# A change to a kernel

A Trainium2 kernel in Tile. Each change is traced through the code before it is run; then its result is given, and at the end why.

## The inputs

From the reference program:

~~~python
D_MODEL = 1024
BATCH = 1
SEQ = 512
DEPTH = 1
MEM_LEN = 256
MIX_WIDTH = D_MODEL
GDN_HEADS = 4
GDN_HEAD_DIM = 128
GDN_WIDTH = GDN_HEADS * GDN_HEAD_DIM
CFM_WIDTH = MIX_WIDTH - GDN_WIDTH
GDN_SHORT_CONV = 4
CHUNK = 64
CFM_KERNEL = 31
XATTN_HEADS = 4
XATTN_HEAD_DIM = D_MODEL // XATTN_HEADS
D_FF = 2816
FFN_CONV = 3
EPS = 1e-6
IN_COLS = 4 * GDN_WIDTH + 2 * GDN_HEADS + 2 * CFM_WIDTH
DEPTH_2 = 2
N_A_LAYERS = DEPTH_2 // 2
N_B_LAYERS = DEPTH_2 - N_A_LAYERS
RET_HEADS = 4
RET_QK_DIM = 256
RET_V_DIM = 512
RET_WIDTH = RET_HEADS * RET_V_DIM
RET_QK_WIDTH = RET_HEADS * RET_QK_DIM
RET_CHUNK = 128
ROPE_BASE = 10000.0
SB_HEADS = 8
SB_QK_DIM = 128
SB_V_DIM = 256
SB_QK_WIDTH = SB_HEADS * SB_QK_DIM
SB_WIDTH = SB_HEADS * SB_V_DIM
SB_BLOCK = 128
_drawn_inputs = setup_inputs
def setup_inputs(seed=0):
    out = dict(first_inputs(seed))
    for name, value in second_inputs(seed + 1).items():
        if name != "x":
            out[name + "_2"] = value
    return out
def setup_inputs(seed=0):
    import zlib
    import numpy as np
    out = dict(_drawn_inputs(seed))
    spreads = {}
    factors = {'cfm_ln_b': 3.114,
     'ffn_conv_b': 2.749,
     'ret_norm_post_2': 5.823,
     'kv_norm_2': 6.609,
     'sb_norm_pre_2': 6.175,
     'sb_norm_post_2': 6.991}
    for name, (base, spread) in spreads.items():
        noise = np.random.default_rng([zlib.crc32(name.encode()), seed]).standard_normal(out[name].shape)
        drawn = base * np.exp(spread * noise) if base else spread * noise
        out[name] = __import__('jax').numpy.asarray(drawn.astype(out[name].dtype))
    for name, factor in factors.items():
        out[name] = (out[name] * factor).astype(out[name].dtype)
    return out
~~~

## The kernel

This version passes the check below. Parts that the changes do not touch are left out, as marked.

~~~python
import math
from collections import deque
from contextlib import ExitStack
import numpy as np
import concourse.bass as bass
import concourse.tile as tile
from concourse import mybir
F32 = mybir.dt.float32
F32R = mybir.dt.float32r
I32 = mybir.dt.int32
AF = mybir.ActivationFunctionType
ALU = mybir.AluOpType
PSUM = bass.MemoryType.PSUM
P = 128
T = 512
NTB = 4
D = 1024
NKB = 8
EPS = 1e-6
MEM = 256
GH = 4
FF = 2816
NFF = FF // P
RSQRT_MAGIC_NEG = 1597463007 - 2147483648
_COLS = {}
# ... lines 26 to 31 left out
NCOL = _ncol
_KCOLS = {}
# ... lines 34 to 38 left out
NKC = _nk
# ... lines 40 to 42 left out
    def put(n, a):
        k[:, _KCOLS[n][0]:_KCOLS[n][1]] = a
# ... lines 45 to 67 left out
def lay_a(w, starts):
    K = w.shape[0]
    return np.ascontiguousarray(np.stack(
        [w[:, s:s + P].reshape(K // P, P, P).transpose(1, 0, 2).reshape(P, K) for s in starts]))
def lay_b(w, order):
    return np.ascontiguousarray(np.stack(
        [w[kg * 256:kg * 256 + 256, c:c + 512].reshape(2, P, 512).transpose(1, 0, 2).reshape(P, 1024)
         for kg, c in order]))
def lay_all(inp):
    f = {n: np.asarray(a) for n, a in inp.items()}
    col = lambda v: v.reshape(-1, P).T
    w_in = f["w_in"][0]
    o = {}
# ... lines 81 to 106 left out
    o["r_vg"] = lay_b(rw, [(k, b + h * 512) for h in range(4) for b in (2048, 4096) for k in range(4)])
    o["r_out"] = lay_b(f["ret_w_out_2"][0], [(2 * h + k, c) for h in range(4) for k in range(2) for c in (0, 512)])
    kv, sw = f["w_kv_2"], f["sb_w_in_2"][0]
    qk = []
# ... lines 111 to 114 left out
    o["s_v"] = lay_b(kv, [(k, 1024 + p * 512) for p in range(4) for k in range(4)])
    o["s_out"] = lay_b(f["sb_w_out_2"][0], [(2 * p + k, c) for p in range(4) for k in range(2) for c in (0, 512)])
    cols = {
        "convw": f["gdn_conv_w"][0].reshape(4, 12, P).transpose(2, 1, 0).reshape(P, 48),
        "gnorm": col(f["gdn_norm_g"][0]),
        "cfmw": f["cfm_dw_w"][0].reshape(31, 4, P).transpose(2, 1, 0).reshape(P, 124),
        "cfmb": col(f["cfm_dw_b"][0]), "lng": col(f["cfm_ln_g"][0]), "lnb": col(f["cfm_ln_b"][0]),
        "fcw": f["ffn_conv_w"][0].reshape(3, 44, P).transpose(2, 1, 0).reshape(P, 132),
        "fcb": col(f["ffn_conv_b"][0]), "kvn": col(f["kv_norm_2"]), "sbn": col(f["sb_norm_pre_2"][0]),
        "g0": col(f["norm_g"][0, 0]), "g2": col(f["norm_g"][0, 2]), "g4": col(f["norm_g"][0, 4]),
        "memg": col(f["mem_norm_g"][0]), "retg": col(f["ret_norm_pre_2"][0]),
        "alog": np.broadcast_to(f["gdn_a_log"][0], (P, 4)), "dtb": np.broadcast_to(f["gdn_dt_bias"][0], (P, 4)),
    }
# ... lines 128 to 130 left out
class Fill:
    def __init__(self):
        self.q = deque()
        self.cost = None
    def add(self, g):
        self.q.append(g)
    def take(self, us):
        while us > 0 and self.q:
            if self.cost is None:
                self.cost = next(self.q[0])
            us -= self.cost
            self.cost = next(self.q[0], None)
            if self.cost is None:
                self.q.popleft()
    def drain(self):
        self.take(1e9)
def run(g):
    for _ in g:
        pass
def block_kernel(ctx, tc, i, out, upto=5):
    nc = tc.nc
    PE, ACT, DVE, GP = nc.tensor, nc.scalar, nc.vector, nc.gpsimd
    ctx.enter_context(tc.manual_schedule(engines={mybir.EngineType.PE, mybir.EngineType.Activation, mybir.EngineType.DVE}))
    const = ctx.enter_context(tc.tile_pool(name="const", bufs=1))
    wp = ctx.enter_context(tc.tile_pool(name="w", bufs=1))
    xp = ctx.enter_context(tc.tile_pool(name="x", bufs=1))
    up = ctx.enter_context(tc.tile_pool(name="u", bufs=1))
    sp = ctx.enter_context(tc.tile_pool(name="s", bufs=1))
    pp = ctx.enter_context(tc.tile_pool(name="ps", bufs=1, space=PSUM))
    NU, NW, NRAW, FI = 44, 6, 3, 1
    NC = {1: 40, 2: 16, 4: 16, 6: 4, 8: 8, 16: 4}
    def U(shape=(P, 512), dt=F32, name="u"):
        return up.tile(list(shape), dt, tag="u", bufs=NU, name=name)
    def UR(name, n=512):
        return U((P, n), F32R, name + "h"), U((P, n), F32R, name + "l")
    def H4(name):
        return up.tile([P, D], F32, tag="h", bufs=4, name=name)
    def ACC(name="acc"):
        return pp.tile([P, 512], F32, tag="acc", bufs=5, name=name)
    def AUX(name="aux", shape=(P, 512)):
        return pp.tile(list(shape), F32, tag="aux", bufs=3, name=name)
    def col(shape, name="c"):
        return sp.tile(list(shape), F32, tag="c%d" % int(np.prod(shape[1:])), bufs=NC[int(np.prod(shape[1:]))], name=name)
    cols = const.tile([P, NCOL], F32, name="cols")
    kc = const.tile([P, NKC], F32, name="kc")
    eps = const.tile([P, 1], F32, name="eps")
    GP.memset(eps, EPS)
    def load_h(engs):
        h = [H4("h%d" % tb) for tb in range(NTB)]
        for tb in range(NTB):
            engs[tb].dma_start(h[tb], i["x"][tb * P:(tb + 1) * P, :])
        return h
    def C(n, k=None):
        a, b = _COLS[n]
        return cols[:, a:b] if k is None else cols[:, a + k:a + k + 1]
    def K(n, a0=0, a1=None):
        a, b = _KCOLS[n]
        return kc[:, a + a0:(b if a1 is None else a + a1)]
    ident = K("ident")
    V = {}
    def f32(ap):
        return ap.bitcast(F32) if ap.dtype != F32 else ap
    class Two:
        def __init__(self, tiles, n):
            self.n, self.t = n, [a.rearrange("p (k c) -> p k c", k=n) for a in tiles]
        def __getitem__(self, d):
            return self.t[d[1] // self.n][d[0], d[1] % self.n, d[2]]
    class Stream:
        def __init__(self):
            self.todo, self.raw, self.ready = deque(), deque(), deque()
        def add(self, srcs, view, scale=None):
            for s in srcs:
                self.todo.append((s, view, scale))
        def load(self, n=NRAW):
            while self.todo and len(self.raw) < n:
                src, view, scale = self.todo.popleft()
                raw = wp.tile([P, 1024], F32, tag="raw", bufs=NRAW, name="raw")
                nc.sync.dma_start(raw, src)
                self.raw.append((raw, view, scale))
        def prep(self, n, spare=False):
            while len(self.ready) < n and (self.raw or self.todo):
                self.load(1)
                raw, view, scale = self.raw.popleft()
                if spare:
                    hi, lo = ([U(dt=F32R, name="wspare") for _ in range(2)] for _ in range(2))
                else:
                    hi = wp.tile([P, 1024], F32R, tag="whi", bufs=NW, name="whi")
                    lo = wp.tile([P, 1024], F32R, tag="wlo", bufs=NW, name="wlo")
                at = lambda a, q: a[q.start // 512][:, q.start % 512:(q.stop - 1) % 512 + 1] if spare else a[:, q]
                w = 1024 // len(scale) if scale else 512 if spare else 1024
                for k in range(1024 // w):
                    q = slice(k * w, (k + 1) * w)
                    if scale is None:
                        ACT.copy(at(hi, q), raw[:, q])
                        DVE.tensor_tensor(at(lo, q), raw[:, q], f32(at(hi, q)), op=ALU.subtract)
                    else:
                        ACT.activation(at(hi, q), raw[:, q], AF.Copy, scale=scale[k])
                        DVE.scalar_tensor_tensor(at(lo, q), raw[:, q], scale[k], f32(at(hi, q)), op0=ALU.mult, op1=ALU.subtract)
                if spare:
                    self.ready.append((Two(hi, 4), Two(lo, 4)))
                else:
                    c = P if view == "a" else 512
                    self.ready.append((hi.rearrange("p (k c) -> p k c", c=c), lo.rearrange("p (k c) -> p k c", c=c)))
                self.load()
        def __call__(self, ahead=2):
            self.prep(1)
            w = self.ready.popleft()
            self.prep(ahead)
            return w
    W = Stream()
    def split(src, hi, lo):
        ACT.copy(hi, src)
        DVE.tensor_tensor(lo, src, f32(hi), op=ALU.subtract)
    def mm3(ps, a, b, start, stop):
        PE.matmul(ps, a[0], b[0], start=start, stop=False)
        PE.matmul(ps, a[0], b[1], start=False, stop=False)
        PE.matmul(ps, a[1], b[0], start=False, stop=stop)
    def kx(t, k):
        return t[0][:, k, :], t[1][:, k, :]
    def cut(t, a, b):
        return t[0][:, a:b], t[1][:, a:b]
    def dense_a(ps, w, x, cs=slice(None)):
        for k in range(NKB):
            if k % 2 == 0:
                yield 1.3
            mm3(ps[:, cs], kx(w, k), (x[0][:, k, cs], x[1][:, k, cs]), k == 0, k == NKB - 1)
    def tokens_b(ps, nk, lhs, kgs=None, ahead=2):
        for kg in (range(nk // 2) if kgs is None else kgs):
            w = W(ahead)
            for tb in range(len(ps)):
                yield 1.3
                for k in range(2):
                    kk = 2 * kg + k
                    mm3(ps[tb], lhs(kk, tb), kx(w, k), kk == 0, kk == nk - 1)
    def xl(x):
        return lambda k, tb: (x[0][:, k, tb * P:(tb + 1) * P], x[1][:, k, tb * P:(tb + 1) * P])
    def rsqrt(x, n, a, b, name="rs", x1=None):
        v, hx, y, q = (col([P, n], name + "_" + c) for c in "vhyq")
        if x1 is not None:
            DVE.tensor_tensor(q, x, x1, op=ALU.add)
            x = q
# ... lines 272 to 278 left out
        for _ in range(3):
# ... lines 280 to 286 left out
    def rsqrt_act(s, a, name):
        y, m, q, r = (col([P, 1], name + "_" + c) for c in "ymqr")
        ACT.activation(y, s, AF.Abs_reciprocal_sqrt, scale=a, bias=eps)
        DVE.tensor_scalar(m, s, -0.5 * a, -0.5 * EPS, op0=ALU.mult, op1=ALU.add)
        DVE.tensor_scalar(q, y, y, m, op0=ALU.mult, op1=ALU.mult)
        DVE.scalar_tensor_tensor(r, q, 1.5, y, op0=ALU.add, op1=ALU.mult)
        return r
    def halves(ap):
        return [ap[:, 0:512], ap[:, 512:1024]]
# ... lines 296 to 300 left out
                    PE.transpose(pt[:, q, t * P:(t + 1) * P],
                                 hs2[t][(kb + q) // 4][:, ((kb + q) % 4) * P:((kb + q) % 4 + 1) * P], ident)
            if gcol is None:
                d = (slice(None), slice(kb, kb + 2), slice(c0, c0 + 256))
                split(pt, x[0][d], x[1][d])
            else:
                for q in range(2):
                    d = (slice(None), kb + q, slice(c0, c0 + 256))
                    ACT.activation(x[0][d], pt[:, q, :], AF.Copy, scale=C(gcol, kb + q))
                for q in range(2):
                    d = (slice(None), kb + q, slice(c0, c0 + 256))
                    DVE.scalar_tensor_tensor(x[1][d], pt[:, q, :], C(gcol, kb + q), f32(x[0][d]),
                                             op0=ALU.mult, op1=ALU.subtract)
            yield
    def new_x(name, n=T):
        return (xp.tile([P, NKB, n], F32R, tag="xhi", name=name + "hi"),
                xp.tile([P, NKB, n], F32R, tag="xlo", name=name + "lo"))
    def gload(ap, name):
        g = [U(name=name + "a"), U(name=name + "b")]
        for k in range(2):
            nc.sync.dma_start(g[k], ap[k * 512:(k + 1) * 512].partition_broadcast(P))
        return g
    class Boundary:
        def __init__(self, g, gcol, name, last):
            self.g, self.gcol, self.name, self.last = g, gcol, name, last
            self.hs, self.steps, self.parts, self.sums = {}, {}, {}, {}
            self.x = None
        def pre(self, tb, k, y):
            yg = U(name="yg")
            s = col([P, 1], self.name + "ys")
            ACT.activation(U(name="junk"), y, AF.Square, accum_out=s)
            DVE.tensor_tensor(yg, y, self.g[k], op=ALU.mult)
            self.parts[tb, k] = yg, s
        def rms(self, s):
            t = col([P, 1], self.name + "t")
            DVE.tensor_tensor(t, s[0], s[1], op=ALU.add)
            return rsqrt_act(t, 1.0 / D, self.name)
        def add(self, tb):
            yg, s = zip(*(self.parts.pop((tb, k)) for k in range(2)))
            r = self.rms(s)
            for k, hh in enumerate(halves(V["h"][tb])):
                DVE.scalar_tensor_tensor(hh, yg[k], r, hh, op0=ALU.mult, op1=ALU.add)
                if self.last:
                    nc.sync.dma_start(out[tb * P:(tb + 1) * P, k * 512:(k + 1) * 512], hh)
        def squares(self, tb):
            self.sums[tb] = [col([P, 1], self.name + "s") for _ in range(2)]
            for k, hh in enumerate(halves(V["h"][tb])):
                ACT.activation(U(name="junk"), hh, AF.Square, accum_out=self.sums[tb][k])
        def norm(self, tb):
            self.scaled(tb, self.rms(self.sums.pop(tb)), tb < 3)
        def rows(self, products):
            for tb, g in enumerate(products):
                next(g)
                if tb == 3 and not self.last:
                    self.turn(0)
                next(g, None)
                if tb == 3 and not self.last:
                    self.squares(2)
                self.add(tb)
                if not self.last:
                    if tb != 2:
                        self.squares(tb)
                    if tb == 3:
                        self.norm(2)
                    if tb != 2:
                        self.norm(tb)
        def scaled(self, tb, r, dve=False):
            h = halves(V["h"][tb])
            self.hs[tb] = hs = [U(name=self.name + "_hs") for _ in range(2)]
            if dve:
                DVE.tensor_scalar(hs[0], h[0], r, None, op0=ALU.mult)
            else:
                ACT.activation(hs[0], h[0], AF.Copy, scale=r)
            DVE.tensor_scalar(hs[1], h[1], r, None, op0=ALU.mult)
        def turn(self, hf, n=4):
            if self.x is None:
                self.x = new_x(self.name)
            if hf not in self.steps:
                self.steps[hf] = turn_pair([self.hs.pop(2 * hf), self.hs.pop(2 * hf + 1)], self.x, hf * 256,
                                           self.gcol, self.name)
            for _ in range(n):
                next(self.steps[hf], None)
    def first_blocks(bd):
        bd.turn(0)
        ws, ps = [], []
        for q in range(4):
            ws.append(W(1))
            ps.append(ACC("first"))
            run(dense_a(ps[q], ws[q], bd.x, slice(0, 256)))
            if q == 2:
                bd.turn(1, 3)
        bd.turn(1)
        W.prep(2)
        for q in range(4):
            run(dense_a(ps[q], ws[q], bd.x, slice(256, 512)))
            yield ps[q]
    def begin_half(lhs, nk, name):
        ps = [ACC(name + "y0") for _ in range(NTB)]
        return ps, tokens_b(ps, nk, lhs, ahead=3)
    def out_half_then_tok(lhs, nk, bd, name, ys=None, first=None):
        ps, g = first if first is not None else begin_half(lhs, nk, name)
        run(g)
        W.prep(3)
        y0 = []
        for tb in range(NTB):
            if ys is None:
                y0.append(U(name=name + "ys"))
                ACT.copy(y0[tb], ps[tb])
            else:
                y0.append(ys[0][tb])
                DVE.tensor_tensor(y0[tb], y0[tb], ps[tb], op=ALU.add)
        W.prep(nk // 2)
        ws = [W(0) for q in range(nk // 2)]
        ACT.activation(col([P, 1], "warm"), eps, AF.Abs_reciprocal_sqrt)
        for tb in range(NTB):
            bd.pre(tb, 0, y0[tb])
        if not bd.last:
            W.prep(NW - nk // 2)
            W.prep(3, True)
        def product(tb):
            p1 = ACC(name + "y1")
            for kk in range(nk):
                mm3(p1, lhs(kk, tb), kx(ws[kk // 2], kk % 2), kk == 0, kk == nk - 1)
                if kk == nk // 2 - 1:
                    yield
            if ys is not None:
                DVE.tensor_tensor(ys[1][tb], ys[1][tb], p1, op=ALU.add)
                p1 = ys[1][tb]
            bd.pre(tb, 1, p1)
        bd.rows(product(tb) for tb in range(NTB))
    def stage1():
        h = [H4("h%d" % tb) for tb in range(NTB)]
        V["h"] = h
        def load_row(tb):
            nc.sync.dma_start(h[tb], i["x"][tb * P:(tb + 1) * P, :])
        ACT.activation(col([P, 1], "warm"), eps, AF.Abs_reciprocal_sqrt)
        load_row(0)
        load_row(1)
        nc.scalar.dma_start(kc[:, 0:P], i["kc"][:, 0:P])
        nc.scalar.dma_start(cols, i["cols"])
        W.load(1)
        load_row(2)
        W.load(2)
        load_row(3)
        W.load(3)
        wab = U((P, 64), F32, "wab")
        nc.sync.dma_start(wab, i["w_ab"])
        nc.sync.dma_start(kc[:, P:], i["kc"][:, P:])
        bd = Boundary(None, "g0", "x1", False)
        def first_norm(tb):
            s = [col([P, 1], "x1s") for _ in range(2)]
            for k, hh in enumerate(halves(h[tb])):
                ACT.activation(U(name="junk"), hh, AF.Square, accum_out=s[k])
            bd.scaled(tb, bd.rms(s), tb == 1)
        first_norm(0)
        first_norm(1)
        W.prep(1)
        bd.turn(0)
        W.prep(3)
        first_norm(2)
        first_norm(3)
        wab2 = U((P, 128), F32R, "wab2")
        wv = wab2.rearrange("p (k two c) -> p k two c", two=2, c=8)
        split(wab.rearrange("p (k c) -> p k c", c=8), wv[:, :, 0, :], wv[:, :, 1, :])
        cf, ca = [None] * 4, [None] * 4
        tapq = deque()
        def taps(n):
            for _ in range(min(n, len(tapq))):
                b, d = tapq.popleft()
                DVE.scalar_tensor_tensor(ca[b][:, d:], cf[b][:, :T - d], C("cfmw", b * 31 + 30 - d), ca[b][:, d:],
                                         op0=ALU.mult, op1=ALU.add)
        def glu(b, pa, pb):
            sg = U(name="cfs")
            ACT.activation(sg, pb, AF.Sigmoid)
            c = U(name="cfc")
            DVE.tensor_tensor(c, pa, sg, op=ALU.mult)
            a = U(name="cfacc")
            ACT.activation(a, c, AF.Identity, scale=C("cfmw", b * 31 + 30), bias=C("cfmb", b))
            cf[b], ca[b] = c, a
            if b % 2:
                tapq.extend((b - q, d) for d in range(1, 31) for q in (1, 0))
        pss = []
        for n, ps in enumerate(first_blocks(bd)):
            pss.append(ps)
            if n % 2:
                glu(n // 2, *pss[-2:])
        x = bd.x
        def cfm_blk(b):
            pa, pb = ACC("cfa"), ACC("cfb")
            yield from dense_a(pa, W(), x)
            yield from dense_a(pb, W(), x)
            glu(b, pa, pb)
        sab = U(name="sab")
        def logits():
            pab = AUX("pab")
            for k in range(NKB):
                for e in range(2):
                    PE.matmul(pab[0:16, :], wab2[:, k * 16:(k + 1) * 16], x[e][:, k, :], start=(k + e == 0),
                              stop=(k + e == NKB))
            ACT.copy(sab[0:16, :], pab[0:16, :])
        gd = const.tile([P, 18, 16], F32, name="gd")
# ... lines 502 to 504 left out
        def decay1():
# ... lines 506 to 516 left out
            ACT.activation(T0, T0, AF.Exp)
            ea = col([P, 4], "ea")
            ACT.activation(ea, C("alog"), AF.Exp)
            yield
# ... lines 521 to 531 left out
        def decay2():
            pg = AUX("pgc", (P, 32))
            PE.matmul(pg[:, 0:16], K("cum"), G, start=True, stop=True)
            PE.matmul(pg[:, 16:32], K("ones"), G, start=True, stop=True)
            DVE.tensor_copy(GC, pg[:, 0:16])
            DVE.tensor_tensor(KD, pg[:, 16:32], GC, op=ALU.subtract)
            DVE.tensor_copy(EGL, pg[:, 16:32])
        def decays(c):
            for hd in range(4):
                ACT.activation(hv(E[c])[:, hd, :], hv(E[c])[:, hd, :], AF.Exp, bias=one(LB, c, hd))
        def decay3():
            decays(2)
            decays(3)
            ACT.activation(KD, KD, AF.Exp)
            ACT.activation(BG, GC, AF.Exp)
            ACT.activation(EGL, EGL, AF.Exp)
            DVE.tensor_tensor(BG, BG, BR, op=ALU.mult)
            DVE.tensor_tensor(KD, KD, RK, op=ALU.mult)
# ... lines 550 to 552 left out
        def conv4(e, hd):
            ps = ACC("qkv")
            yield from dense_a(ps, W(), x)
            blk = e * 4 + hd
            a = U(name="qkva")
            ACT.activation(a, ps, AF.Copy, scale=C("convw", blk * 4 + 3))
            for d in range(1, 4):
                DVE.scalar_tensor_tensor(a[:, d:], ps[:, :T - d], C("convw", blk * 4 + 3 - d), a[:, d:],
                                         op0=ALU.mult, op1=ALU.add)
            raws[e][hd] = a
        def silu(e, hd):
            ACT.activation(raws[e][hd], raws[e][hd], AF.Silu)
        def hv(t):
            return t.rearrange("p (h c) -> p h c", h=4)
        def one(a, c, hd):
            return a[:, c * 4 + hd:c * 4 + hd + 1]
        def bch(a, c, n=P):
            return a[:, c * 4:c * 4 + 4].unsqueeze(2).broadcast_to((P, 4, n))
        def rows(src, c, name):
            pr = AUX(name)
            for hd in range(4):
                PE.transpose(pr[:, hd * P:(hd + 1) * P], one(src, c, hd).broadcast_to((P, P)), ident)
            return pr
        def by_rows(e, hd):
            pt = AUX("byr")
            for c in range(4):
                PE.transpose(hv(pt)[:, c, :], raws[e][hd][:, c * P:(c + 1) * P], ident)
            if e:
                kr[hd] = U(name="kr")
                ACT.copy(kr[hd], pt)
            junk = U(name="junk")
            for c in range(4):
                ACT.activation(hv(junk)[:, c, :], hv(pt)[:, c, :], AF.Square, accum_out=one(KS if e else QS, c, hd))
        gate = []
        def gate_tok():
            ws = []
            for tb in range(NTB):
                ps = ACC("gate")
                for kk in range(8):
                    if tb == 0 and kk % 2 == 0:
                        ws.append(W(1))
                    yield 0.65
                    mm3(ps, xl(x)(kk, tb), kx(ws[kk // 2], kk % 2), kk == 0, kk == 7)
                gate.append(U(name="gate"))
                ACT.activation(gate[tb], ps, AF.Silu)
        b4 = lambda a, n=4: a.unsqueeze(1).broadcast_to((P, n, a.shape[1]))
        def lengths():
            DVE.tensor_copy(RK, rsqrt(KS, 16, 1.0, EPS, "l2"))
            DVE.tensor_scalar(QE, QS, EPS * P, EPS * EPS * P, op0=ALU.mult, op1=ALU.add)
            DVE.tensor_tensor(BR, BE, RK, op=ALU.mult)
        E = [None] * 4
        def decay_rows(c):
            pr = rows(GC, c, "gcr")
            e = U(name="E")
            DVE.tensor_tensor(hv(e), hv(pr), b4(K("neg")), op=ALU.add)
            E[c] = e
        d1 = decay1()
        logits()
        for n in range(8):
            run(conv4(n % 2, n // 2))
            if n == 0:
                next(d1)
            else:
                silu((n - 1) % 2, (n - 1) // 2)
            taps(2)
            if n == 1:
                run(d1)
            elif n:
                by_rows(n % 2, n // 2 - 1)
# ... lines 622 to 626 left out
        by_rows(0, 3)
        run(conv4(2, 0))
        by_rows(1, 3)
        lengths()
        silu(2, 0)
        ACT.activation(LB, RK, AF.Ln)
        DVE.tensor_tensor(LB, LB, GC, op=ALU.subtract)
        run(conv4(2, 1))
        decays(0)
        decays(1)
        F = Fill()
# ... lines 638 to 642 left out
        M = [H4("M%d" % k) for k in range(2)]
        half = lambda t, c: t[c // 2][:, (c % 2) * 512:(c % 2) * 512 + 512]
        def cs(c):
            return slice(c * P, (c + 1) * P)
        for c in range(4):
            pk = AUX("kk")
            for hd in range(4):
                PE.matmul(hv(pk)[:, hd, :], kh[hd][:, cs(c)], kh[hd][:, cs(c)], start=True, stop=True)
            pb = rows(BR, c, "br")
            um = U(name="U")
# ... lines 653 to 655 left out
            for hd in range(4):
                PE.matmul(hv(pq)[:, hd, :], kh[hd][:, cs(c)], qh[hd][:, cs(c)], start=True, stop=True)
            at = U(name="AT")
            DVE.tensor_tensor(at, pq, E[c], op=ALU.mult)
# ... lines 660 to 680 left out
        def turn_back():
            for c in range(4):
                pm = AUX("mt")
                for hd in range(4):
                    PE.transpose(hv(pm)[:, hd, :], hv(half(Ti, c))[:, hd, :], ident)
                ACT.copy(half(M, c), pm)
# ... lines 687 to 690 left out
        for lv in range(6):
            s = 2 << lv
            even = lambda a: a.rearrange("p (b two s) -> p b two s", two=2, s=s)[:, :, 0, :]
            X = []
            for pr in range(2):
                pl = ACC("lt")
                plv = pl.rearrange("p (c h m) -> p c h m", c=2, h=4)
                for q in range(2):
                    for hd in range(4):
                        PE.matmul(plv[:, q, hd, :], hv(Um[pr * 2 + q])[:, hd, :],
                                  even(hv(half(Ti, pr * 2 + q))[:, hd, :]), start=True, stop=True)
                xx = U(name="X")
                DVE.tensor_tensor(xx.rearrange("p (h m) -> p h m", m=64), pl.rearrange("p (h m) -> p h m", m=64),
# ... lines 704 to 709 left out
            for pr in range(2):
                px = AUX("tx")
                pxv = px.rearrange("p (c h m) -> p c h m", c=2, h=4)
                for q in range(2):
                    for hd in range(4):
                        PE.matmul(pxv[:, q, hd, :], hv(half(M, pr * 2 + q))[:, hd, :], X[pr][:, q, hd, :], start=True, stop=True)
                te = Ti[pr].rearrange("p (hb two s) -> p hb two s", two=2, s=s)[:, :, 0, :]
                DVE.tensor_tensor(te, te, px.rearrange("p (hb s) -> p hb s", s=s), op=ALU.subtract)
# ... lines 718 to 722 left out
            if lv > 2:
                next(mem_norm, None)
        F.take(1)
        kd, kbg, bv, qg, wT, pvn = ({} for _ in range(6))
        def keys(c):
            if c:
                kbg[c] = U(name="kbg")
                for hd in range(4):
                    DVE.tensor_scalar(hv(kbg[c])[:, hd, :], kr[hd][:, cs(c)], one(BG, c, hd), None, op0=ALU.mult)
            if c < 3:
                kd[c] = U(name="kd")
                for hd in range(4):
                    DVE.tensor_scalar(hv(kd[c])[:, hd, :], kr[hd][:, cs(c)], one(KD, c, hd), None, op0=ALU.mult)
        def values(c):
            pv = AUX("vt")
            for hd in range(4):
                PE.transpose(hv(pv)[:, hd, :], vh[hd][:, cs(c)], ident)
            bv[c] = U(name="bv")
            for hd in range(4):
                ACT.activation(hv(bv[c])[:, hd, :], hv(pv)[:, hd, :], AF.Copy, scale=one(BE, c, hd))
        def queries(c):
            pr = rows(GC, c, "gcr")
            qg[c] = U(name="qg")
            ACT.activation(qg[c], pr, AF.Exp)
            for hd in range(4):
                DVE.tensor_tensor(hv(qg[c])[:, hd, :], hv(qg[c])[:, hd, :], qh[hd][:, cs(c)], op=ALU.mult)
        def wmat(c):
            pw = AUX("w")
            for hd in range(4):
                PE.matmul(hv(pw)[:, hd, :], hv(kbg[c])[:, hd, :], hv(half(M, c))[:, hd, :], start=True, stop=True)
            wT[c] = U(name="wT")
            ACT.activation(wT[c], pw, AF.Copy, scale=-1.0)
        def vnew(c):
            pvn[c] = ACC("vn")
            for hd in range(4):
                PE.matmul(hv(pvn[c])[:, hd, :], hv(half(M, c))[:, hd, :], hv(bv[c])[:, hd, :], start=(hd == 0),
                          stop=(c == 0 and hd == 3))
        keys(0)
        values(0)
# ... lines 762 to 769 left out
        S = None
        for c in range(4):
# ... lines 772 to 781 left out
            if c < 3:
# ... lines 783 to 787 left out
                for hd in range(4):
                    PE.matmul(hv(pS)[:, hd, :], hv(kd[c])[:, hd, :], hv(vn)[:, hd, :], start=True, stop=True)
                if c:
                    DVE.tensor_tensor(Sn, Sn, pS, op=ALU.add)
                else:
                    DVE.tensor_copy(Sn, pS)
            for hd in range(4):
                PE.matmul(hv(po)[:, hd, :], hv(AT[c])[:, hd, :], hv(vn)[:, hd, :], start=(c == 0 and hd == 0), stop=(hd == 3))
            S = Sn
            if c < 2:
# ... lines 798 to 810 left out
            if c == 2:
                xm, kT, v = tuple(Two([up.tile([P, 1024], F32R, tag="h", bufs=4, name="xm") for _ in range(2)], 4)
                                   for _ in range(2)), [], {}
                turn = turn_pair(ms, xm, 0, "memg", "xm")
                next(turn)
        F.take(1)
        next(turn)
        ron = rsqrt(SSQ, 16, 1.0 / P, QE, "on")
        F.take(1)
        next(turn)
        F.take(1)
        next(turn)
        F.add(memory_k(xm, kT))
        F.add(memory_v(xm, v))
        oT = [None] * 4
        def gated(c):
            for hd in range(4):
                o = hv(osb[c])[:, hd, :]
                DVE.scalar_tensor_tensor(o, o, one(ron, c, hd), hv(gate[c])[:, hd, :], op0=ALU.mult, op1=ALU.mult)
# ... lines 830 to 841 left out
        def cfm_finish():
            mv = col([P, 4, 2], "lnmv")
            pts = []
            for tb in range(NTB):
# ... lines 846 to 849 left out
                ACT.copy(cn, pt)
                st = col([P, 6], "lnst")
                DVE.bn_stats(st, cn)
                DVE.bn_aggr(mv[:, tb, :], st)
                pts.append(cn)
            r = rsqrt(mv[:, :, 1], 4, 1.0, EPS, "ln")
            nb = col([P, 4], "lnnb")
            DVE.scalar_tensor_tensor(nb, mv[:, :, 0], -1.0, r, op0=ALU.mult, op1=ALU.mult)
            W.prep(4)
            for tb in range(NTB):
                ACT.activation(pts[tb], pts[tb], AF.Identity, scale=r[:, tb:tb + 1], bias=nb[:, tb:tb + 1])
# ... lines 861 to 871 left out
        cT = []
        def lhs(k, tb):
            if k < 4:
                return kx(oT[tb], k)
            return cut(cT[k - 4], tb * P, (tb + 1) * P)
        first = [ACC("woy0") for _ in range(NTB)]
        F.add(tokens_b(first, 8, lhs, (0, 1), 3))
        while tapq:
            taps(1)
# ... lines 881 to 884 left out
        V["h"] = load_h([nc.sync] * 4)
        return lhs, kT, v, (first, tokens_b(first, 8, lhs, (2, 3), 3))
    def memory_rows():
        ms, s = [], col([P, 2], "mems")
        for mb in range(2):
            m = [U(name="mema"), U(name="memb")]
# ... lines 891 to 893 left out
        def norm():
            q = [col([P, 2], "memq") for _ in range(2)]
            for mb in range(2):
                for k in range(2):
                    ACT.activation(U(name="junk"), ms[mb][k], AF.Square, accum_out=q[k][:, mb:mb + 1])
            yield
            r = rsqrt(q[0], 2, 1.0 / D, EPS, "mem", x1=q[1])
            yield
            for mb in range(2):
                for k in range(2):
                    ACT.activation(ms[mb][k], ms[mb][k], AF.Copy, scale=r[:, mb:mb + 1])
            yield
        return ms, norm()
    def memory_k(x, kT):
        for b in range(0, 8, 2):
            kh, kl = UR("mk")
            ps = ACC("mk")
            for q in range(2):
                w = W()
                for us in dense_a(ps[:, q * MEM:(q + 1) * MEM], w, x):
                    yield us / 2
            split(ps, kh, kl)
            for q in range(2):
                kT.append((kh[:, q * MEM:(q + 1) * MEM], kl[:, q * MEM:(q + 1) * MEM]))
    def memory_v(x, v):
        for hf in range(2):
            ps = [ACC("mv") for _ in range(2)]
            yield from tokens_b(ps, 8, xl(x))
            for mb in range(2):
                v[mb, hf] = UR("mv")
                split(ps[mb], *v[mb, hf])
    def stage2(bd, kT, v):
        q = {}
        oT = {}
        def evac_q(b, ps):
            q[b] = UR("xq")
            split(ps, *q[b])
        def qblk(b):
            ps = ACC("xq")
            run(dense_a(ps, W(), bd.x))
            evac_q(b, ps)
        prob = {}
        def scores(hd):
            scs, nms = [], []
            for t2 in range(2):
                sc = AUX("xsc")
                scv = sc.rearrange("p (t m) -> p t m", t=2)
                for t1 in range(2):
                    tb = t2 * 2 + t1
                    for e in range(2):
                        mm3(scv[:, t1, :], cut(q[hd * 2 + e], tb * P, (tb + 1) * P), kT[hd * 2 + e], e == 0, e == 1)
                mx = col([P, 2], "mx")
                DVE.tensor_reduce(mx, scv, axis=mybir.AxisListType.X, op=ALU.max)
                nm = col([P, 2], "nm")
                DVE.tensor_scalar(nm, mx, -1.0 / 16, None, op0=ALU.mult)
                scs.append(scv)
                nms.append(nm)
            for t2 in range(2):
                sm = col([P, 2], "sm")
                p = U(name="p").rearrange("p (t m) -> p t m", t=2)
                for t1 in range(2):
# ... lines 955 to 960 left out
        pts = {}
        def turn(hd):
            pt_ = [UR("pt") for _ in range(2)]
            for mb in range(2):
                pt = AUX("xpt")
                for tb in range(NTB):
                    PE.transpose(pt[:, tb * P:(tb + 1) * P], prob[hd, tb // 2][:, tb % 2, mb * P:(mb + 1) * P], ident)
                split(pt, *pt_[mb])
            pts[hd] = pt_
        def pv(hd):
            for e in range(2):
                po = AUX("xo")
                c0 = (hd % 2) * 256 + e * P
                for mb in range(2):
                    mm3(po, cut(v[mb, hd // 2], c0, c0 + P), pts[hd][mb], mb == 0, mb == 1)
                o = UR("xo")
                split(po, *o)
                oT[hd * 2 + e] = o
        for b, ps in enumerate(first_blocks(bd)):
            evac_q(b, ps)
        lhs = lambda k, tb: cut(oT[k], tb * P, (tb + 1) * P)
        scores(0)
        qblk(4)
        turn(0)
        qblk(5)
        pv(0)
        scores(1)
        qblk(6)
        turn(1)
        qblk(7)
        pv(1)
        scores(2)
        first = begin_half(lhs, 8, "xo")
        scores(3)
        turn(2)
        F = Fill()
        F.add(first[1])
        F.take(5)
        turn(3)
        F.take(1)
        pv(2)
        F.take(4)
        pv(3)
        return lhs, first
    def stage3(bx, bd):
        parts = (12, 10)
        m = {}
        def evac(e, b, ps):
            blk = e * NFF + b
            a = U(name="upc")
            ACT.activation(a, ps, AF.Identity, scale=C("fcw", blk * 3 + 2), bias=C("fcb", blk))
            for d in range(1, 3):
                DVE.scalar_tensor_tensor(a[:, d:], ps[:, :T - d], C("fcw", blk * 3 + 2 - d), a[:, d:],
                                         op0=ALU.mult, op1=ALU.add)
            return a
        def glu(b, c0, c1):
            ACT.activation(c0, c0, AF.Silu)
            DVE.tensor_tensor(c0, c0, c1, op=ALU.mult)
            m[b] = UR("m")
            split(c0, *m[b])
        def up(b):
            cc = []
            for e in range(2):
                ps = ACC("up")
                run(dense_a(ps, W(), bx.x))
                cc.append(evac(e, b, ps))
            glu(b, *cc)
        cc = []
        for n, ps in enumerate(first_blocks(bx)):
            cc.append(evac(n % 2, n // 2, ps))
            if n % 2:
                glu(n // 2, *cc[-2:])
        n0 = parts[0]
        for b in range(2, n0 + 1):
            up(b)
        ys = []
        lhs = lambda k, tb: cut(m[k], tb * P, (tb + 1) * P)
        for hf in range(2):
            ps = [ACC("dn") for _ in range(NTB)]
            run(tokens_b(ps, n0, lhs))
            yh = [U(name="fy") for _ in range(NTB)]
            for tb in range(NTB):
                ACT.copy(yh[tb], ps[tb])
            ys.append(yh)
        for b in range(n0 + 1, NFF):
            up(b)
        lhs1 = lambda k, tb: cut(m[n0 + k], tb * P, (tb + 1) * P)
        out_half_then_tok(lhs1, parts[1], bd, "dn", ys=ys)
    def out_add(ys, lhs, name):
        W.prep(4)
        ws = [W(0) for q in range(4)]
        W.prep(2)
        for tb in range(NTB):
            for hf in range(2):
                ps = ACC(name + "y")
                for kk in range(4):
                    yield 0.65
                    mm3(ps, lhs(kk, tb), kx(ws[(kk // 2) * 2 + hf], kk % 2), kk == 0, kk == 3)
                if ys[hf][tb] is None:
                    ys[hf][tb] = U(name=name + "ys")
                    ACT.copy(ys[hf][tb], ps)
                else:
                    DVE.tensor_tensor(ys[hf][tb], ys[hf][tb], ps, op=ALU.add)
    def packed(name):
        u = [UR(name), UR(name), UR(name, 256)]
        return [cut(u[0], 0, 512), cut(u[1], 0, 384), cut(u[2], 0, 256), cut(u[1], 384, 512)]
    def stage4(bx, bd):
        cosT, sinT = U(name="cos"), U(name="sin")
        nc.sync.dma_start(cosT, i["rope"][:, 0:512])
        nc.sync.dma_start(sinT, i["rope"][:, 512:1024])
        ys = [[None] * NTB, [None] * NTB]
        qk = {}
        def rope(e, p1, p2):
            r = []
            for f1, f2, op in ((cosT, sinT, ALU.subtract), (sinT, cosT, ALU.add)):
                a, b = U(name="ra"), U(name="rb")
                DVE.tensor_tensor(a, p1, f1, op=ALU.mult)
                DVE.tensor_tensor(b, p2, f2, op=ALU.mult)
                DVE.tensor_tensor(a, a, b, op=op)
                r.append(UR("rq"))
                split(a, *r[-1])
            qk[e] = r
        def av(v, sc, on):
            mv = col([P, 4, 2], "rmv")
            for tb in range(NTB):
                po = AUX("ro")
                for j in range(tb + 1):
                    c0 = (tb - j) * P
                    mm3(po, cut(sc[j], c0, c0 + P), v[j], j == 0, j == tb)
                o = U(name="ron")
                ACT.copy(o, po)
                st = col([P, 6], "rst")
                DVE.bn_stats(st, o)
                DVE.bn_aggr(mv[:, tb, :], st)
                on.append(o)
            r = rsqrt(mv[:, :, 1], 4, 1.0, EPS, "rln")
            nb = col([P, 4], "rnb")
            DVE.scalar_tensor_tensor(nb, mv[:, :, 0], -1.0, r, op0=ALU.mult, op1=ALU.mult)
            for tb in range(NTB):
                ACT.activation(on[tb], on[tb], AF.Identity, scale=r[:, tb:tb + 1], bias=nb[:, tb:tb + 1])
        def gated(o, gps):
            sg = U(name="rsg")
            ACT.activation(sg, gps, AF.Silu)
            DVE.tensor_tensor(o, o, sg, op=ALU.mult)
        def turn(o, oT):
            pt = AUX("rot")
            for q in range(4):
                PE.transpose(pt[:, q * P:(q + 1) * P], o[:, q * P:(q + 1) * P], ident)
            t = UR("ro")
            split(pt, *t)
            oT.append([a.rearrange("p (k t) -> p k t", k=4) for a in t])
        def qk_heads(hd, between):
            for e in range(2):
                p = []
                for f in range(2):
                    p.append(ACC("rq"))
                    run(dense_a(p[f], W(), bx.x))
                    between(e * 2 + f)
                if e:
                    W.prep(4)
                rope(e, *p)
        kept = None
        for hd in range(4):
            dt = U(name="rd")
            nc.sync.dma_start(dt, i["rd"][hd])
            if hd == 0:
                p = []
                for n, ps in enumerate(first_blocks(bx)):
                    p.append(ps)
                    if n % 2:
                        rope(n // 2, *p[-2:])
            else:
                o_, oT_ = on, []
                qk_heads(hd, lambda n: [turn(o_[k], oT_) for k in ((0, 1), (2, 3), (), ())[n]])
                if hd < 3:
                    run(out_add(ys, lambda k, tb, oT_=oT_: kx(oT_[tb], k), "ro"))
                else:
                    kept = oT_
            vps = [ACC("rv") for _ in range(NTB)]
            run(tokens_b(vps, 8, xl(bx.x)))
            v = []
            for tb in range(NTB):
                v.append(UR("rv"))
                split(vps[tb], *v[tb])
            sc = packed("rs")
            for j in range(NTB):
                n = T - j * P
                ps = AUX("rsc")
                for e in range(2):
                    mm3(ps[:, :n], cut(qk[1][e], j * P, (j + 1) * P), cut(qk[0][e], j * P, T), e == 0, e == 1)
                s = U(name="rsd")
                DVE.tensor_tensor(s[:, :n], ps[:, :n], dt[:, :n], op=ALU.mult)
                split(s[:, :n], *sc[j])
            on = []
            gps = [ACC("rg") for _ in range(NTB)]
            g = tokens_b(gps, 8, xl(bx.x))
            for _ in range(5):
                next(g)
            av(v, sc, on)
            run(g)
            for tb in range(NTB):
                gated(on[tb], gps[tb])
        oT = []
        lhs = lambda k, tb: kx(kept[tb], k) if k < 4 else kx(oT[tb], k - 4)
        first = begin_half(lhs, 8, "ro")
        F = Fill()
        F.add(first[1])
        F.take(5)
        for tb in range(NTB):
            turn(on[tb], oT)
            F.take(1.3)
        out_half_then_tok(lhs, 8, bd, "ro", ys=ys, first=first)
    def stage5(bx, bd):
        sc = 128 ** -0.5
# ... lines 1175 to 1177 left out
        def evac(e, ps):
            qk[e] = UR("sq")
            split(ps, *qk[e])
        for p in range(4):
# ... lines 1182 to 1184 left out
            else:
                for e in range(4):
                    ps = ACC("sqk")
                    run(dense_a(ps, W(), bx.x))
                    evac(e, ps)
                if p < 3:
                    run(out_add(ys, lhs, "so"))
                else:
                    kept = lhs
            wr, wts, sgs, oT = {}, {}, {}, []
            def zed(hd):
                wr[hd] = []
                for tb in range(NTB):
                    L = (tb + 1) * P
                    z = AUX("z")
                    mm3(z[:, :L], cut(qk[2 + hd], tb * P, L), cut(qk[hd], 0, L), True, True)
                    n, b = U(name="sn"), U(name="sb")
                    ACT.activation(n[:, :L], z[:, :L], AF.Sigmoid, scale=-sc)
# ... lines 1203 to 1209 left out
                    wr[hd].append(b)
            def turn(hd):
                wts[hd] = packed("sw")
                for j in range(NTB):
                    pt = AUX("wt")
                    for tb in range(j, NTB):
                        PE.transpose(pt[:, (tb - j) * P:(tb - j + 1) * P], wr[hd][tb][:, j * P:(j + 1) * P], ident)
                    split(pt[:, :T - j * P], *wts[hd][j])
            def gblk(g):
                ps = ACC("sg")
                run(dense_a(ps, W(), bx.x))
                sg = U(name="ssg")
                ACT.activation(sg, ps, AF.Sigmoid)
                DVE.tensor_tensor(sg, sg, ps, op=ALU.mult)
                sgs[g] = sg
# ... lines 1225 to 1230 left out
                        PE.matmul(po[:, j * P:], a[0], w[0], start=j == 0, stop=False)
                        PE.matmul(po[:, j * P:], a[0], w[1], start=False, stop=False)
                        PE.matmul(po[:, j * P:], a[1], w[0], start=False, stop=j == 3)
                    sg = sgs[hd * 2 + e]
                    DVE.tensor_tensor(sg, sg, po, op=ALU.mult)
                    o = UR("so")
                    split(sg, *o)
                    oT.append(o)
            vps = [ACC("sv") for _ in range(NTB)]
            g = tokens_b(vps, 8, xl(bx.x))
            if p == 0:
                for _ in range(5):
                    next(g)
            zed(0)
            run(g)
            v = []
            for tb in range(NTB):
                v.append(UR("sv"))
                split(vps[tb], *v[tb])
            turn(0)
            zed(1)
            gblk(0)
            gblk(1)
            pv(0)
            turn(1)
            gblk(2)
            gblk(3)
            pv(1)
            lhs = lambda k, tb, oT=oT: cut(oT[k], tb * P, (tb + 1) * P)
        last = lambda k, tb: (kept if k < 4 else lhs)(k % 4, tb)
        out_half_then_tok(last, 8, bd, "so", ys=ys)
    kvn = [C("kvn", k) for k in range(8)]
    sbn = [C("sbn", k) for k in range(8)]
    def weight_order():
        W.add(i["w_in"][0:4], "a")
        W.add([i["w_in"][8 + 3 * hd + e] for hd in range(4) for e in range(2)], "a")
        W.add([i["w_in"][8 + 3 * hd + 2] for hd in range(4)], "a")
        W.add(i["w_in"][4:8], "a")
        W.add(i["w_gate"], "b")
        W.add(i["xa_k"], "a")
        W.add(i["xa_v"], "b")
        for q in range(8):
            W.add([i["w_out"][q]], "b", [C("gnorm", 0)] * 2 if q % 4 < 2 else None)
        W.add(i["xa_q"], "a")
        W.add(i["xa_o"], "b")
        W.add(i["f_up"][0:26], "a")
        W.add(i["f_dn"][0:12], "b")
        W.add(i["f_up"][26:44], "a")
        W.add(i["f_dn"][12:22], "b")
        for hd in range(4):
            W.add(i["r_qk"][hd * 4:hd * 4 + 4], "a")
            if hd in (1, 2):
                W.add(i["r_out"][(hd - 1) * 4:hd * 4], "b")
            W.add(i["r_vg"][hd * 8:hd * 8 + 8], "b")
        W.add([i["r_out"][8 + 2 * q + hf] for hf in range(2) for q in range(4)], "b")
        for p in range(4):
            for e in range(4):
                W.add([i["s_qk"][p * 4 + e]], "a", kvn if e < 2 else sbn)
            if p in (1, 2):
                W.add(i["s_out"][p * 4 - 4:p * 4], "b")
            for k in range(4):
                W.add([i["s_v"][p * 4 + k]], "b", kvn[2 * k:2 * k + 2])
            W.add(i["s_g"][p * 4:p * 4 + 4], "a", sbn)
        W.add([i["s_out"][8 + 2 * q + hf] for hf in range(2) for q in range(4)], "b")
    weight_order()
    lhs, kT, v, first = stage1()
    b1 = Boundary(gload(i["norm_g"][1], "gp"), "g2", "x2", upto == 1)
    out_half_then_tok(lhs, 8, b1, "wo", first=first)
    if upto < 2:
        return
    lhs, first = stage2(b1, kT, v)
    b2 = Boundary(gload(i["norm_g"][3], "gp"), "g4", "x3", upto == 2)
    out_half_then_tok(lhs, 8, b2, "xo", first=first)
    if upto < 3:
        return
    b3 = Boundary(gload(i["norm_g"][5], "gp"), "retg", "x4", upto == 3)
    stage3(b2, b3)
    if upto < 4:
        return
    b4 = Boundary(gload(i["ret_post"][0], "gp"), None, "x5", upto == 4)
    stage4(b3, b4)
    if upto < 5:
        return
    b5 = Boundary(gload(i["sb_post"][0], "gp"), None, "x6", True)
    stage5(b4, b5)
def kernel(**inputs):
    import concourse.bacc as _bacc
    from concourse.bass_utils import run_bass_kernel_spmd as _run
    nc = _bacc.Bacc("TRN2", target_bir_lowering=False, num_devices=1)
    arrays, args = {}, {}
    for name, a in lay_all(inputs).items():
        arrays[f"in_{name}_dram"] = a
        args[name] = nc.dram_tensor(f"in_{name}_dram", a.shape, mybir.dt.from_np(a.dtype), kind="ExternalInput").ap()
    out = nc.dram_tensor("out_0_dram", (T, D), F32, kind="ExternalOutput").ap()
    with tile.TileContext(nc) as tc, ExitStack() as ctx:
        block_kernel(ctx, tc, args, out)
    r = _run(nc, [arrays], core_ids=[0])
    return r.results[0]["out_0_dram"].reshape(1, T, D)
~~~

## The check

Each version is built for the chip and then run in the instruction-level simulator with its race detector on. The run must end, and the outputs must be finite and agree with the reference within bounds. A version can fail by a data race, a semaphore race, a deadlock, NaN or inf, wrong values, a read of memory that it has not written, or a refusal by the build. The simulator fills memory that was never written with NaN and refuses most reads of bytes that still belong to an earlier tile. Tile gives a tile its slot at its first write; tiles of one tag take their slots in the order in which the code first writes them, while other ready work may be reordered; a deadlock over slots is found when the kernel is built.

## Change 1, to the kernel above

~~~diff
--- before.py
+++ after.py
@@ -350,10 +350,13 @@
             self.scaled(tb, self.rms(self.sums.pop(tb)), tb < 3)
         def rows(self, products):
             for tb, g in enumerate(products):
-                next(g)
                 if tb == 3 and not self.last:
-                    self.turn(0)
-                next(g, None)
+                    for _ in range(2):
+                        next(g)
+                    for _ in range(4):
+                        self.turn(0, 1)
+                        next(g, None)
+                run(g)
                 if tb == 3 and not self.last:
                     self.squares(2)
                 self.add(tb)
@@ -400,7 +403,11 @@
     def out_half_then_tok(lhs, nk, bd, name, ys=None, first=None):
         ps, g = first if first is not None else begin_half(lhs, nk, name)
         run(g)
-        W.prep(3)
+        W.prep(nk // 2)
+        if not bd.last:
+            W.prep(nk // 2 + 3, True)
+        ws = [W(0) for q in range(nk // 2)]
+        ACT.activation(col([P, 1], "warm"), eps, AF.Abs_reciprocal_sqrt)
         y0 = []
         for tb in range(NTB):
             if ys is None:
@@ -409,19 +416,13 @@
             else:
                 y0.append(ys[0][tb])
                 DVE.tensor_tensor(y0[tb], y0[tb], ps[tb], op=ALU.add)
-        W.prep(nk // 2)
-        ws = [W(0) for q in range(nk // 2)]
-        ACT.activation(col([P, 1], "warm"), eps, AF.Abs_reciprocal_sqrt)
         for tb in range(NTB):
             bd.pre(tb, 0, y0[tb])
-        if not bd.last:
-            W.prep(NW - nk // 2)
-            W.prep(3, True)
         def product(tb):
             p1 = ACC(name + "y1")
             for kk in range(nk):
                 mm3(p1, lhs(kk, tb), kx(ws[kk // 2], kk % 2), kk == 0, kk == nk - 1)
-                if kk == nk // 2 - 1:
+                if kk % 2 and kk > nk - 8 and kk < nk - 1:
                     yield
             if ys is not None:
                 DVE.tensor_tensor(ys[1][tb], ys[1][tb], p1, op=ALU.add)
@@ -1055,7 +1056,7 @@
                 ps = ACC(name + "y")
                 for kk in range(4):
                     yield 0.65
-                    mm3(ps, lhs(kk, tb), kx(ws[(kk // 2) * 2 + hf], kk % 2), kk == 0, kk == 3)
+                    mm3(ps, lhs(kk, tb), kx(ws[hf * 2 + kk // 2], kk % 2), kk == 0, kk == 3)
                 if ys[hf][tb] is None:
                     ys[hf][tb] = U(name=name + "ys")
                     ACT.copy(ys[hf][tb], ps)
@@ -1117,7 +1118,7 @@
                     run(dense_a(p[f], W(), bx.x))
                     between(e * 2 + f)
                 if e:
-                    W.prep(4)
+                    W.prep(3)
                 rope(e, *p)
         kept = None
         for hd in range(4):
@@ -1280,14 +1281,14 @@
         for hd in range(4):
             W.add(i["r_qk"][hd * 4:hd * 4 + 4], "a")
             if hd in (1, 2):
-                W.add(i["r_out"][(hd - 1) * 4:hd * 4], "b")
+                W.add([i["r_out"][(hd - 1) * 4 + q] for q in (0, 2, 1, 3)], "b")
             W.add(i["r_vg"][hd * 8:hd * 8 + 8], "b")
         W.add([i["r_out"][8 + 2 * q + hf] for hf in range(2) for q in range(4)], "b")
         for p in range(4):
             for e in range(4):
                 W.add([i["s_qk"][p * 4 + e]], "a", kvn if e < 2 else sbn)
             if p in (1, 2):
-                W.add(i["s_out"][p * 4 - 4:p * 4], "b")
+                W.add([i["s_out"][p * 4 - 4 + q] for q in (0, 2, 1, 3)], "b")
             for k in range(4):
                 W.add([i["s_v"][p * 4 + k]], "b", kvn[2 * k:2 * k + 2])
             W.add(i["s_g"][p * 4:p * 4 + 4], "a", sbn)
~~~

### Trace

1. The hunks, in order.
- `rows`: at tb 3 of a non-last boundary, two `next(g)`, then four pairs of `self.turn(0, 1)` and `next(g, None)`; then `run(g)` for every tb. Tags "aux", "acc", "xhi", "xlo".
- `out_half_then_tok`: `W.prep(nk // 2)`, then `W.prep(nk // 2 + 3, True)`, the pop of `ws` and the warm activation, all now before the y0 evacuation. Tags "whi", "wlo", "raw", "u".
- The old `W.prep(NW - nk // 2)` and `W.prep(3, True)` after the first `pre` loop are gone.
- `product`: a new yield condition.
- `out_add`: weight index `ws[hf * 2 + kk // 2]`.
- `qk_heads`: `W.prep(3)` in place of `W.prep(4)`.
- `weight_order`: the r_out and s_out blocks of four now arrive as 0, 2, 1, 3.

2. Generator steps. For nk = 8 the condition holds at kk = 1, 3, 5; for nk = 10 at kk = 3, 5, 7. That is three yields each. At tb 3 the first two `next(g)` reach yields one and two, the first pair reaches yield three, and the second pair finishes the product, `bd.pre(3, 1, p1)` included. The remaining two meet `next(g, None)` on a finished generator, which is legal, and `run(g)` does nothing. `turn(0, 1)` four times equals the old `turn(0)`. Its `hs` for tb 0 and 1 were made by `norm(0)` and `norm(1)` on earlier trips, so the source is written.

3. Could writing the new x at tb 3 meet a live reader of the old x? The products read `lhs`, made of oT, cT, m or kept tiles; `bx.x` has no reader left by then. This stays sound.

4. Order of the output weights. `r_out` is laid as (2h+k, c) with k outer: 0 is (k0,c0), 1 is (k0,c512), 2 is (k1,c0), 3 is (k1,c512). Fetched as 0, 2, 1, 3, `ws[0..3]` is k0c0, k1c0, k0c1, k1c1. For hf = 1, kk = 2 the index is 3, k1c512, as needed. For hf = 0, kk = 2 it is 1, k1c0. `s_out` has the same layout, so the values agree.

5. `W.prep(3)` in `qk_heads`: `out_add` itself opens with `W.prep(4)` before its four `W(0)`, and head 3 goes to `tokens_b`, whose `W` preps. Nothing pops an empty queue.

6. Spare weights: are the three blocks all of view "a"? After the second-half weights come xa_q, f_up, r_qk or s_qk, all "a". `Two(hi, 4)` splits eight k blocks of 128 into two tiles of four, which matches. With eight scales w is 128, and `at` stays inside one 512-column tile. Queue order is right too: the first nk/2 ready items are ordinary, and `ws` takes exactly those. Those take at most five of the six "whi" slots. Contents are right.

7. Slots of tag "u". Each spare block allocates hi as two and lo as two U tiles: four slots. The old code gave nk = 8 one spare (NW - 4 = 2 ordinary, then up to 3) and nk = 10 two spares. Now every non-last call makes three, 12 slots. NU is 44. Do they fit in every stage?

8. Stage 3, nk = 10. `m[12..21]` is 10 pairs, 20 slots; ys is 8; the gains of b3 are 2; spares 12: total 42. The y0 tiles are the ys[0] tiles. `pre` adds a junk and a yg, reaching 44, then the ys tile frees. It fits exactly. Stage 2: oT 16, gains 2, spares 12, y0 4: 34. Stage 4: kept 8, oT 8, ys 8, gains 2, spares 12: 38. Both fit.

9. Stage 1, the call `out_half_then_tok(lhs, 8, b1, "wo", first=first)`. `memory_k` makes four `UR("mk")`, 8 slots, and `memory_v` four `UR("mv")`, 8 slots; both are queued in F ahead of the output product and are read only in stage 2. `gload` for b1 takes 2. `lhs` returns hi/lo pairs: four `oT[tb]` of four k blocks (512 columns) and four `cT`, so 16 tiles of 512 columns. All are read again by the second-half products.

10. The lines allocating oT and cT are left out (partly `gated`, `cfm_finish`). Could they sit outside "u"? Tag "h" is refilled by `load_h` with all four slots before the return. Tags "xhi" and "xlo" are taken by b1's `turn(0)` while product(3) still needs lhs, so a placement there would block the passing version too. The remaining room is 208 KiB less u 88, x 32, h 16 and w 60, which is 12 KiB before constants and columns; 16 tiles need 32 KiB. So most, and by style all, are U tiles.

11. Total before the spares: 8 + 8 + 2 + 16 = 34. In the old order: 34 + 4 yg + 4 spare = 42, plus one junk and one yg is 44, just fitting. The new order asks 34 + 12 = 46 before any y0, then y0 makes 50.

12. Could PE free slots meanwhile? "acc" has five slots: `first` holds four, whose only readers are the `ACT.copy(y0[tb], ps[tb])` lines, now behind the spare preparation. One slot is free, so product(0) can run on the ready `ws`, and afterwards `oT[0]` frees 2 slots. That admits the third spare: 46 - 2 = 44. The previous step's demand is thus met up to the spares, but not beyond.

13. Next, `y0[0]` needs a "u" slot and none is free. The spares are read only in stage 2's `first_blocks`; kT and v later still; cT until product(3); `oT[1]` until product(1). Product(1) needs an "acc" slot: ps[0] waits for the copy into `y0[0]`, and product(0)'s p1 waits for `bd.pre(0, 1, p1)`, behind that same copy on ACT. ACT, DVE and PE are under `manual_schedule`, so that order stands. The cycle is closed: y0[0] waits for product(1), product(1) waits for y0[0].

14. Weighing. Yields, weight order and spare views hold; stage 3 lands on exactly 44. The stage 1 call overruns the 44 "u" slots by several, in a cycle independent of timing. It comes before any output, and a slot deadlock is found when the kernel is built. The residual doubt is the unseen allocation of oT and cT, which the byte count nearly closes. The forecast is a deadlock.

Verdict before the run: it deadlocks (chance of passing: 8 in 100).

### Result

The version deadlocked.

~~~text
DeadlockException: Deadlock detected!
Tile woys_3182 (needed by I-3183, InstTensorCopy from kernel.py::415) is waiting for a slot of tag 'u' of pool 'u' (bufs=44); all of that tag's slots are held by ch_2893, ch_2916, ch_2933, ch_2958, cl_2894, cl_2917, cl_2934, cl_2959, gpa_3078, gpb_3079, mkh_2409, mkh_2517, mkh_2586, mkh_2655, mkl_2410, mkl_2518, mkl_2587, mkl_2656, mvh_2864, mvh_2868, mvh_2994, mvh_2998, mvl_2865, mvl_2869, mvl_2995, mvl_2999, oh_2435, oh_2460, oh_2487, ol_2436, ol_2461, ol_2488, wspare_3150, wspare_3151, wspare_3152, wspare_3153, wspare_3160, wspare_3161, wspare_3162, wspare_3163, wspare_3170, wspare_3171, ws [cut]
Tile woy1_3272 (needed by I-3273, InstMatmult from kernel.py::245) is waiting for a slot of tag 'acc' of pool 'ps' (bufs=5); all of that tag's slots are held by woy0_2491, woy0_2492, woy0_2493, woy0_2494, woy1_3210.
Tile raw_3550 (needed by I-3551, InstDMACopy from kernel.py::208) is waiting for a slot of tag 'raw' (without tag= or offset=, a tile's tag is its name) of pool 'w' (bufs=3); all of that tag's slots are held by raw_3158, raw_3168, raw_3178.
If the tiles on a line above must be live at the same time, raise bufs= for their tag or give some of them another tag.
  line 1326, in kernel: with tile.TileContext(nc) as tc, ExitStack() as ctx:
~~~

## Trying a fix

Steps 11 to 13 found it: `woys_3182` wants a 45th "u" slot while spares hold 12. `woy1_3210` plus four `woy0` fill "acc", blocking `woy1_3272`. The "u" list is cut. The line `W.prep(nk // 2 + 3, True)` must make fewer spares, using the free "whi"/"wlo" slots first.

~~~diff
--- before.py
+++ after.py
@@ -406,4 +406,5 @@
         W.prep(nk // 2)
         if not bd.last:
+            W.prep(NW)
             W.prep(nk // 2 + 3, True)
         ws = [W(0) for q in range(nk // 2)]
~~~

Six ordinary blocks leave one spare for nk = 8, so stage 1 asks 34 + 4 + 4 y0 + junk + yg = 44 and then stays within 44. For nk = 10 two spares remain, below the earlier stage 3 total. Queue order and the three blocks ahead stay. The sixth "whi" slot waits only for products already issued. The zero margin in stage 1 and a fault hidden behind it, in the interleaved turns or `out_add`, are the remaining risks; a pass is likely. Chance of passing: 88 in 100.

The patched version passed the check.

The run confirms that the build now orders every slot and that the outputs agree; the patched version was not run on a chip. The patch cures the fault: fewer spares are made, so the y0 tiles get their slots and the waits no longer close a cycle. It gives up the added spares, two at nk = 8 and one at nk = 10, and can fill all 44 slots in the `wo` call. The margin there is not zero, as the try has it: `product(0)` needs only `ws` and the fifth "acc" slot, not the y0 copies, so it can free the two slots of `oT[0]` and lower the 44 to 42. The patch keeps the earlier preparation and the rest of the change, whose hunks no run tested alone.

## Why change 1 failed

A slot is taken at the tile's first write and comes free only after its last use, while the manual order of PE, ACT and DVE stands. Once a tag has no slot left, the next tile gets one only if what must free it does not itself wait, through that order or another tag, for the tile that asks. This comes from the check's text, the code and the message. Before the change, the y0 copies stood ahead of the spares, so the "acc" banks were emptied first, and at nk = 8 a single spare was made.

On a chip. The build stops while the instructions are being ordered, so no program exists and nothing reaches a chip.

The trace in hindsight. Steps 9, 12 and 13 decided it, with step 11's demand of 46 and then 50 for the new order, and the message bears them out.

Step 11 is false where the old order, at 42, "plus one junk and one yg is 44, just fitting". By `bd.pre(0, 1, p1)` product(0) has ended and released its o pair, so that point is 42 - 2 + 2 = 42.

Step 10 inferred the unprinted place of oT and cT from bytes; the names in the message settle that doubt. Step 8's counts for stages 2, 3 and 4, made with three spares, were not run: the failing build stopped in the `wo` call, and the patched version makes fewer spares.

To carry over. When weight preparation that borrows slots of a shared tag moves ahead of PSUM evacuations needing that tag, add up the live tiles at the fullest call site and check that what would free a slot does not itself wait for the evacuation.
